# A change to a kernel

A Trainium2 kernel in Tile. Each change is traced through the code before it is run; then its result is given, and at the end why.

## The inputs

From the reference program:

~~~python
D_MODEL = 2048
BATCH = 1
SEQ = 256
DEPTH = 2
D_ATTN = D_MODEL
D_SSM = D_MODEL
D_MIX = D_ATTN + D_SSM
HEAD_DIM = 128
N_HEADS_ATTN = D_ATTN // HEAD_DIM
N_KV_GROUPS = 2
HEADS_PER_GROUP = N_HEADS_ATTN // N_KV_GROUPS
KV_WIDTH = N_KV_GROUPS * HEAD_DIM
CMP_BLOCK = 32
CMP_STRIDE = 16
CMP_RATIO = CMP_BLOCK // CMP_STRIDE
CMP_HIDDEN = 256
SLC_BLOCK = 64
N_SELECT = 16
WINDOW = 512
Q_BLOCK = 128
ROPE_THETA = 10000.0
NEG_INF = -1e30
SEL_FORCED = 1e4
SSM_HEAD_DIM = 64
N_HEADS_SSM = D_SSM // SSM_HEAD_DIM
N_SSM_GROUPS = 8
SSM_HEADS_PER_GROUP = N_HEADS_SSM // N_SSM_GROUPS
D_STATE = 128
CONV_WIDTH = 4
CONV_DIM = D_SSM + 2 * N_SSM_GROUPS * D_STATE
SSD_CHUNK = 256
PROJ_WIDTHS = (D_ATTN, KV_WIDTH, KV_WIDTH, KV_WIDTH, KV_WIDTH, KV_WIDTH, KV_WIDTH,
               3 * N_HEADS_ATTN, D_ATTN, CONV_DIM, N_HEADS_SSM, D_SSM)
D_PROJ = sum(PROJ_WIDTHS)
POS_OFFSET_MAX = 4096
kernel_name = "hymba_nsa_mamba2_hybrid"
_first_inputs = setup_inputs
~~~

The reference program's inputs, by name, type and shape:

~~~text
x: float32 [1, 256, 2048]
positions: int32 [1, 256]
norm_w: float32 [2, 2048]
w_in: float32 [2, 2048, 11856]
cmp_pe_k: float32 [2, 32, 128]
cmp_w1_k: float32 [2, 32, 128, 256]
cmp_w2_k: float32 [2, 256, 128]
cmp_pe_v: float32 [2, 32, 128]
cmp_w1_v: float32 [2, 32, 128, 256]
cmp_w2_v: float32 [2, 256, 128]
conv_w: float32 [2, 4, 4096]
conv_b: float32 [2, 4096]
dt_bias: float32 [2, 32]
a_log: float32 [2, 32]
d_skip: float32 [2, 32]
norm_attn_w: float32 [2, 2048]
norm_ssm_w: float32 [2, 2048]
w_out: float32 [2, 4096, 2048]
final_norm_w: float32 [2048]
~~~

## The kernel

This version passes the check below. Parts that the changes do not touch are left out, as marked.

~~~python
from contextlib import ExitStack
import numpy as np
import concourse.bacc as bacc
import concourse.bass as bass
import concourse.tile as tile
from concourse import mybir
from concourse._compat import with_exitstack
from concourse.bass_utils import run_bass_kernel_spmd
F32 = mybir.dt.float32
F32R = mybir.dt.float32r
I32 = mybir.dt.int32
AF = mybir.ActivationFunctionType
OP = mybir.AluOpType
SEQ, DM, DEPTH = 256, 2048, 2
NK = DM // 128
EPS = 1e-6
NEG = -1e30
O_Q, O_KC, O_VC, O_KS, O_VS, O_KW, O_VW = 0, 2048, 2304, 2560, 2816, 3072, 3328
O_GATE, O_ZA, O_X, O_B, O_C, O_DT, O_ZS = 3584, 3632, 5680, 7728, 8752, 9776, 9808
P_NW, P_CW, P_CB, P_DS, P_NA, P_NS = 0, 16, 144, 176, 192, 208
P_PE, P_DTB, P_AL, P_FN, NP_ = 224, 288, 320, 352, 368
C_ID, C_MK, C_M2, C_CM, C_RV, C_I4, C_IF, C_SG, NC_ = 0, 128, 512, 768, 800, 801, 833, 834, 835
NF = 4
WARM = (1, 2, 1, 1, 1, 1, 1, 0)
WAITS = [1, 0, 0, 4, 0, 2, 0, 0, 0, 2, 0, 2, 0, 0, 0, 1, 1, 2, 0, 0, 0, 1, 1, 0, 3, 3, 2, 2, 0, 2, 1, 1, 2, 1, 0, 1, 1, 1, 1, 4, 3, 1, 1, 3, 4, 0, 1, 0, 0, 4, 4, 2, 2, 0, 1, 2, 0, 2, 2, 0, 1, 1, 1, 3]
EN = 3
ROPE, SINW = 37, 2
W1S, W1N, W1B = 8, 2, 4
def coltiles():
    t = [("gd", 0)]
    for g in range(8):
        t += [("C", g), ("B", g), ("x", 2 * g), ("x", 2 * g + 1), ("z", 2 * g), ("z", 2 * g + 1)]
    t += [("kc", 0), ("kc", 1), ("vc", 0), ("vc", 1)]
    t += [("q", 0), ("q", 1), ("ks", 0), ("kw", 0), ("ks", 1), ("kw", 1)]
    t += [("vs", 0), ("vw", 0), ("vs", 1), ("vw", 1)]
    for p in range(8):
        if p < 7:
            t += [("q", 2 * p + 2), ("q", 2 * p + 3)]
        t += [("za", 2 * p), ("za", 2 * p + 1)]
    return t
COL0 = {"C": O_C, "B": O_B, "x": O_X, "z": O_ZS, "kc": O_KC, "vc": O_VC, "ks": O_KS,
        "kw": O_KW, "vs": O_VS, "vw": O_VW, "q": O_Q, "za": O_ZA}
def items():
    out = []
    n = 0
    s = None
    tiles = coltiles()
    out += [("p",) + t + (hf,) for hf in range(2) for t in tiles[:NF]]
    for kind, i in tiles[NF:]:
        for hf in range(2):
            out.append(("p", kind, i, hf))
            if kind == "kc" and s is None:
                s = 0
            if s is not None:
                s += 1
                while n < 32 and s >= W1S and n < (s - W1S + W1N) // W1N * W1B:
                    out.append(("w", n // 16, n % 16))
                    n += 1
    tail = out[-4:]
    del out[-4:]
    for half in range(2):
        for d in range(NK):
            out += [("o", d, 2 - 2 * half, half), ("o", d, 3 - 2 * half, half)]
            if half == 0 and d == 1:
                out += tail
    return out
ITEMS = items()
WITEMS = [it for it in ITEMS if it[0] != "w"]
NS = len(WITEMS)
NW1 = 32
@with_exitstack
def body(ctx: ExitStack, tc: tile.TileContext, wst, w1, xin, pos, w2, par, con, y):
    nc = tc.nc
    ACT, DVE, PE, POOL = nc.scalar, nc.vector, nc.tensor, nc.gpsimd
    RS, RA = 5, 1
    FIRST = ((0, 256), (256, 512), (512, 1024))
    NR, NH, NL, LH, LL = 5, 4, 4, 2, 2
    pp = ctx.enter_context(tc.tile_pool(name="pp", bufs=1))
    qq = ctx.enter_context(tc.tile_pool(name="qq", bufs=1, space=bass.MemoryType.PSUM))
    dd = ctx.enter_context(tc.tile_pool(name="dd", bufs=1, space=bass.MemoryType.DRAM))
    ctx.enter_context(tc.manual_schedule())
    cnt = [0]
    def sb(shape, tag, dt=F32, bufs=1):
        cnt[0] += 1
        return pp.tile(shape, dt, tag=tag, name=f"{tag}_{cnt[0]}", bufs=bufs)
    def pst(tag, shape=(128, 512), bufs=1):
        cnt[0] += 1
        return qq.tile(list(shape), F32, tag=tag, name=f"p{tag}_{cnt[0]}", bufs=bufs)
    def W(k):
        for _ in range(WAITS[k]):
            yield
    table = [None]
    def act(out, in_, f=AF.Copy, **kw):
        if f in (AF.Ln, AF.Exp) and table[0] != AF.Exp:
            ACT.preload_act_table_set("natural_log_exp_and_others")
            table[0] = AF.Exp
        elif f in (AF.Silu, AF.Sin):
            table[0] = f
        ACT.activation(out, in_, f, **kw)
    def tt(out, a, b, op):
        DVE.tensor_tensor(out, a, b, op=op)
    def stt(out, a, s, b, op0, op1):
        DVE.scalar_tensor_tensor(out, a, s, b, op0=op0, op1=op1)
    def f(ap):
        return ap.bitcast(F32)
    def lo(out, full, hi):
        tt(out, full, f(hi), OP.subtract)
    def mm(out, lhsT, rhs, start, stop):
        PE.matmul(out, lhsT, rhs, start=start, stop=stop, skip_group_check=True)
    def mm3(out, ah, al, bh, bl, start, stop):
        mm(out, ah, bh, start, False)
        mm(out, ah, bl, False, False)
        mm(out, al, bh, False, stop)
    raw, hi_t, lo_t = {}, {}, {}
    state = {"dma": 0, "hi": 0, "lo": 0}
    def pump_dma():
        while state["dma"] < min(state["lo"] + NR, DEPTH * NS):
            d = state["dma"]
            raw[d] = sb([128, 1024], "wr", bufs=NR)
            nc.sync.dma_start(raw[d], wst[d])
            state["dma"] += 1
    def split(i, part=1024):
        while state["hi"] < min(i + LH + 1, DEPTH * NS):
            j = state["hi"]
            state["hi"] += 1
            hi_t[j] = sb([128, 1024], "wh", F32R, bufs=NH)
            for c in range(0, 1024, part):
                act(hi_t[j][:, c:c + part], raw[j][:, c:c + part])
        while state["lo"] < min(i + LL + 1, DEPTH * NS):
            j = state["lo"]
            state["lo"] += 1
            lo_t[j] = sb([128, 1024], "wl", F32R, bufs=NL)
            for c in range(0, 1024, part):
                lo(lo_t[j][:, c:c + part], raw[j][:, c:c + part], hi_t[j][:, c:c + part])
            pump_dma()
    xw = sb([128, NK + NK * SEQ], "xT")
    nw0 = xw[:, 0:NK]
    xT = xw[:, NK:].rearrange("p (a b) -> p a b", a=NK)
    cst = sb([128, NC_], "con")
    prm = sb([128, NP_], "par")
    attn = sb([128, NK, SEQ], "att")
    reg = attn.rearrange("p a b -> p (a b)")
    posi = sb([128, SEQ], "sin").bitcast(I32)
    def pump_one():
        d = state["dma"]
        raw[d] = sb([128, 1024], "wr", bufs=NR)
        nc.sync.dma_start(raw[d], wst[d])
        state["dma"] += 1
    def load_x(a, b):
        c = NK + SEQ * a if a else 0
        nc.sync.dma_start(xw[:, c:NK + SEQ * b], xin[:, c:NK + SEQ * b])
    raw[0] = sb([128, 1024], "wr", bufs=NR)
    state["dma"] = 1
    for a, b in FIRST:
        nc.scalar.dma_start(raw[0][:, a:b], wst[0][:, a:b])
    load_x(0, 1)
    load_x(1, 4)
# ... lines 158 to 163 left out
    pump_one()
    nc.sync.dma_start(prm, par[0])
    nc.sync.dma_start(cst, con)
    pump_dma()
    ident = cst[:, C_ID:C_ID + 128]
    mk3 = cst[:, C_MK:C_MK + 384]
    ones = cst[:, C_MK + 128:C_MK + 256]
# ... lines 171 to 175 left out
    eps = sb([128, 1], "eps")
# ... lines 177 to 179 left out
    sq = [None]
    cosT = sb([128, SEQ], "cos")
    sinT = [None]
    def rope_tables():
        for _ in range(ROPE):
# ... lines 185 to 192 left out
        MG = 12582912.0
# ... lines 194 to 205 left out
        src = ang
# ... lines 207 to 210 left out
        PI = float(np.nextafter(np.float32(np.pi), np.float32(0)))
        DVE.tensor_scalar(r, r, PI, -PI, op0=OP.min, op1=OP.max)
        for _ in range(SINW):
            yield
        act(sn, r, AF.Sin)
        act(ang, r, AF.Sin, scale=0.5)
        yield
        tt(ang, ang, ang, OP.mult)
        yield
        DVE.tensor_scalar(cosT, ang, -2.0, 1.0, op0=OP.mult, op1=OP.add)
        yield
        DVE.tensor_scalar(sn, sn, cst[:, C_SG:C_SG + 1], None, op0=OP.mult)
    one = sb([128, 1], "one", F32R)
    onr = one.to_broadcast([128, 128])
    KT = [sb([128, 2, 2, 272], f"KT{g}", F32R) for g in range(2)]
    VC = [sb([96, 2, 128], f"VC{g}", F32R) for g in range(2)]
    PC = [None]
    for t in KT:
        POOL.memset(f(t[:, :, 0, 256:272]), 0.0)
    hd = sb([128, 2, 128], "hd")
    POOL.memset(hd, 0.0)
    hg = hd.rearrange("p b (g n) -> p b g n", g=2)
    cs = sb([128, 2, 32], "cs")
    dts = sb([128, 2, 32], "dts")
    gates = sb([128, 2, 48], "gates")
    def rms(srcs, n, v, y0, end=False, on=None, w=None):
        ps = pst("t", bufs=2)
        for j, a in enumerate(srcs):
            mm(ps[:, :256], ones if on is None else on, a, j == 0, j == len(srcs) - 1)
        yield from W(w[0]) if w else (None,)
        act(y0, ps[:, :256], AF.Ln, scale=1.0 / n, bias=eps)
        act(y0, y0, AF.Exp, scale=-0.5)
        if end:
            DVE.tensor_scalar(v, ps[:, :256], 1.0 / n, EPS, op0=OP.mult, op1=OP.add)
        else:
            act(v, ps[:, :256], AF.Identity, scale=1.0 / n, bias=eps)
        yield from W(w[1]) if w else (None,)
        stt(v, v, -0.5, y0, OP.mult, OP.mult)
        tt(v, v, y0, OP.mult)
        stt(v, v, 1.5, y0, OP.add, OP.mult)
    def sumsq(x_ap, first):
        if first:
            sq[0] = sb([128, 256], "SQ")
            act(sq[0], x_ap, AF.Square)
        else:
            t = sb([128, 256], "ev")
            act(t, x_ap, AF.Square)
            POOL.tensor_tensor(sq[0], sq[0], t, op=OP.add)
    sides = []
    pending = []
    def tick():
        for s in list(sides):
            try:
                next(s)
            except StopIteration:
                sides.remove(s)
    def after(fn):
        pending.append(fn)
    rr = [None]
    def rmul(dst):
        POOL.tensor_tensor(dst, dst, rr[0], op=OP.mult)
    def evac(ps, dst, mul=True):
        t = sb([128, 256], "ev")
        act(t, ps[:, 256:512])
        tt(dst, ps[:, :256], t, OP.add)
        if mul:
            rmul(dst)
    def scaled(src, wcol, dst):
        act(dst[:, :256], src, scale=wcol)
        stt(dst[:, 256:], src, wcol, f(dst[:, :256]), OP.mult, OP.subtract)
    def rope(u, c, s):
        n = u.shape[-1]
        t = sb([128, 256], "rt")
        t = t[:, :n] if len(u.shape) == 2 else t[:, :u.shape[1] * n].rearrange("p (a b) -> p a b", b=n)
        tt(t[0:64], u[64:128], s[64:128], OP.mult)
        tt(t[64:128], u[0:64], s[0:64], OP.mult)
        tt(u, u, c, OP.mult)
        tt(u, u, t, OP.add)
    wz = sb([128, 512], "za", F32R)
    DVE.memset(f(wz), 0.0)
    pz = pst("b2", (128, 1024))[:, 0:512]
    for _ in range(6):
        mm(pz, wz[:, 0:128], wz, True, True)
    h = [None] * NK
    def make_h(a, b):
        for k in range(a, b):
            h[k] = sb([128, 512], f"h{k}", F32R)
            scaled(xT[:, k], nw0[:, k:k + 1], h[k])
    state["hi"] = state["lo"] = 1
    hi_t[0] = sb([128, 1024], "wh", F32R, bufs=NH)
    lo_t[0] = sb([128, 1024], "wl", F32R, bufs=NL)
    for j, (a, b) in enumerate(FIRST):
        make_h((0, 1, 2)[j], (1, 2, 4)[j])
        act(hi_t[0][:, a:b], raw[0][:, a:b])
        lo(lo_t[0][:, a:b], raw[0][:, a:b], hi_t[0][:, a:b])
    make_h(4, 8)
    split(1 - LH)
    nc.gpsimd.dma_start(posi, bass.AP(tensor=pos.tensor, offset=pos.offset, ap=[[0, 128], [1, SEQ]]))
    xf = xT.rearrange("p a b -> p (a b)")
    def square(c):
        act(reg[:, c:c + 1024], xf[:, c:c + 1024], AF.Square)
    def first_slots(slot):
        if slot < 2:
            make_h(8 + 4 * slot, 12 + 4 * slot)
            square(1024 * slot)
        elif slot == 2:
            square(2048)
            tt(reg[:, 0:1024], reg[:, 0:1024], reg[:, 1024:2048], OP.add)
        elif slot == 3:
            square(3072)
            tt(reg[:, 0:1024], reg[:, 0:1024], reg[:, 2048:3072], OP.add)
        elif slot == 4:
            tt(reg[:, 0:1024], reg[:, 0:1024], reg[:, 3072:4096], OP.add)
            tt(reg[:, 0:512], reg[:, 0:512], reg[:, 512:1024], OP.add)
    sqs = [reg[:, 0:256], reg[:, 256:512]]
    for L in range(DEPTH):
        hn, sn = "hs"[L % 2], "sh"[L % 2]
        nxt = [None] * NK
        ms = [None] * NK
        V = [[None] * 2 for _ in range(2)]
        C = {}
        w1t = []
        def pump_w1(n):
            while len(w1t) < min(n, NW1):
                t = sb([128, 2, 256], "V", bufs=4)
                nc.sync.dma_start(t, w1[L * NW1 + len(w1t)])
                w1t.append(t)
        def gd_side(G):
            while not rr:
                yield
            rmul(G)
# ... lines 342 to 344 left out
            if L == 0:
                sides.append(rope_tables())
            yield from W(28)
            ps = pst("t", bufs=2).rearrange("p (a b) -> p a b", a=4)
            for b in range(2):
                PE.transpose(ps[:, b, :], G[:, b * 128:b * 128 + 128], ident)
            yield from W(29)
            x, e, z, q = (reg[:, 3584 + 64 * j:3648 + 64 * j].rearrange("p (a b) -> p a b", a=2) for j in range(4))
# ... lines 353 to 379 left out
            cT = sb([128, 256], "rt")[0:32]
            act(cT, ps[0:32, :256])
            cum = C["cum"] = dd.tile([32, 256], F32, tag="cum", name=f"cum_{L}", bufs=2)
# ... lines 383 to 395 left out
            DVE.tensor_scalar(gv[:, 0, :, 0], gv[:, 0, :, 0], rv, None, op0=OP.mult)
        def conv_side(U, dst, ct):
            while not rr:
                yield
# ... lines 400 to 410 left out
        def spread_side(g):
            while "cum" not in C:
                yield
            E = C["E", g] = sb([128, 1536], "B", bufs=2).rearrange("p (h l) -> p h l", h=4)
            cum = C["cum"]
            for to, a, b in ((0, 0, 256), (256, 128, 256)):
                src = bass.AP(tensor=cum.tensor, offset=cum.offset + 1024 * g + a,
                              ap=[[0, 128], [256, 4], [1, b - a]])
                nc.sync.dma_start(E[:, :, to:to + b - a], src)
        def ssm_side(g, CV):
# ... lines 421 to 442 left out
            E = C["E", g]
# ... lines 444 to 508 left out
        def build_U(u, g, kv):
            U = C["U", kv]
            pe = prm[:, P_PE + 32 * kv:P_PE + 32 * kv + 32]
            yield from W(43)
            DVE.tensor_copy(U[:, 16:32, g, 15], pe[:, 16:32])
            v = u.rearrange("p (c i) -> p i c", i=16)
            for r in range(2):
                n = 16 - r
                tt(U[:, r * 16:r * 16 + 16, g, 0:n], v[:, :, r:16],
                   pe[:, r * 16:r * 16 + 16, None].to_broadcast([128, 16, n]), OP.add)
        def cmp_side(kv, acc):
            s = sb([128, 256], "uu", bufs=3)
# ... lines 521 to 560 left out
        def k_side(u, g, b):
            yield from W(53)
            rope(u, cosT, sinT[0])
            yield from W(54)
            u = u.rearrange("p (a b) -> p a b", a=2)
            c = slice(128 * b, 128 * b + 128)
            act(KT[g][:, 0, :, c], u)
            yield from W(55)
            lo(KT[g][:, 1, :, c], u, KT[g][:, 0, :, c])
            C["nk"] = C.get("nk", 0) + 1
# ... lines 571 to 583 left out
        def q_side(u, i):
            yield from W(60)
            while C["py"] < 7:
                yield
            Q = C["Q", i] = sb([128, 2, 256], "Q", F32R, bufs=2)
            rope(u, cosT, sinT[0])
            yield from W(61)
            act(Q[:, 0], u)
            yield from W(62)
            lo(Q[:, 1], u, Q[:, 0])
            if i % 2:
                sides.append(att_side(i // 2, (C["Q", i - 1], Q)))
        SC = -float(128 ** -0.5)
        def att_side(p, Q):
# ... lines 598 to 601 left out
            A = sb([128, 1600], "A")
            S = A[:, 64:1600].rearrange("p (h c) -> p h c", h=2)
# ... lines 604 to 606 left out
            def scores(hh):
                s0 = pst("b1")
                for i, (a, b) in enumerate(((0, 0), (0, 1), (1, 0))):
                    mm(s0[:, :272], Q[hh][:, a, 0:128], kt[:, b, 0, :], i == 0, i == 2)
                s1 = pst("b2", (128, 1024))
                for i, (a, b) in enumerate(((0, 0), (0, 1), (1, 0))):
                    mm(s1[:, 0:272], Q[hh][:, a, 128:256], kt[:, b, 0, :], i == 0, i == 2)
                    mm(s1[:, 512:768], Q[hh][:, a, 128:256], kt[:, b, 1, 0:256], i == 0, i == 2)
                return s0, s1.rearrange("p (a b) -> p a b", a=2)
            def views(hh):
                s = S[:, hh]
                return [s[:, 0:128], s[:, 128:256], Sc[:, hh, 0],
                        s[:, 256:512].rearrange("p (a b) -> p a b", a=2),
                        s[:, 512:768].rearrange("p (a b) -> p a b", a=2), Sc[:, hh, 1]]
            def ttr(o, i, m, acc):
                DVE.tensor_tensor_reduce(out=o, in0=i, in1=m, op0=OP.add, op1=OP.min, scale=SC,
                                         scalar=3e38, accum_out=acc)
            def masked(hh, s0, s1):
                v = views(hh)
                ins = [(s0[:, 0:128], m2[:, 1]), (s0[:, 128:256], m2[:, 1]), (s0[:, 256:272], cm[:, 0]),
                       (s1[:, :, 0:128], m2), (s1[:, :, 128:256], m2), (s1[:, 0, 256:272], cm[:, 1])]
                for j, (i, m) in enumerate(ins):
                    ttr(v[j], i, m, nm[:, hh, j // 3, j % 3:j % 3 + 1])
            def expo(hh):
                v = views(hh)
                for j in range(6):
                    act(v[j], v[j], AF.Exp, scale=-1.0, bias=nm[:, hh, j // 3, j % 3:j % 3 + 1],
                        accum_out=sm[:, hh, j // 3, j % 3:j % 3 + 1])
# ... lines 635 to 662 left out
            PH = sb([128, 1536], "B", F32R, bufs=2)
            PL = sb([128, 1536], "B", F32R, bufs=2)
# ... lines 665 to 723 left out
                sq[0] = sb([128, 256], "SQ")
# ... lines 725 to 730 left out
                r = sb([128, 256], "uu", bufs=3)
                yield from rms([sq[0]], DM, r, sb([128, 256], "uu", bufs=3))
# ... lines 733 to 743 left out
                    C["prm"] = sb([128, NP_], "par")
                    nc.gpsimd.dma_start(C["prm"], par[L + 1])
        ma = [None] * NK
        def on_coltile(kind, i, ps):
            if kind == "gd":
                G = sb([128, 512], "za")[:, 0:256]
                evac(ps, G, False)
                sides.append(gd_side(G))
            elif kind in ("C", "B", "x"):
                g = i // 2 if kind == "x" else i
                if kind == "x":
                    assert C.get("cv", -1) >= g - 2
                if kind == "C":
                    if g % 2:
                        t = reg[:, 0:1536]
                    else:
                        if g == 0:
                            C["A"] = sb([128, 1600], "A")
                        t = C["A"][:, 0:1536]
                    C["CV"] = t.rearrange("p (a b) -> p a b", a=6)
                U = sb([128, 256], "uu", bufs=3)
                evac(ps, U, False)
                ct = {"C": 24 + i, "B": 16 + i, "x": i}[kind]
                s = {"C": 0, "B": 1, "x": 2 + i % 2}[kind]
                sides.append(conv_side(U, C["CV"][:, s], ct))
            elif kind == "z":
                evac(ps, C["CV"][:, 4 + i % 2])
                if i % 2:
                    sides.append(ssm_side(i // 2, C["CV"]))
                else:
                    sides.append(spread_side(i // 2))
            elif kind in ("kc", "vc"):
                if i == 0 and kind == "kc":
                    C["w2"] = sb([128, 4, 128], "za")
                    nc.gpsimd.dma_start(C["w2"], w2[L])
                    pump_w1(4)
                    for j, X in ((1, sb([128, 1600], "A")), (0, sb([128, 1536], "B", bufs=2))):
                        C["U", j] = X[:, 0:1024].rearrange("p (r g n) -> p r g n", r=32, g=2)
                u = sb([128, 256], "uu", bufs=3)
                evac(ps, u)
                sides.append(build_U(u, i, int(kind == "vc")))
            elif kind in ("ks", "kw", "vs", "vw"):
                u = sb([128, 256], "uu", bufs=3)
                evac(ps, u)
                sides.append((k_side if kind[0] == "k" else v_side)(u, i, int(kind[1] == "w")))
            elif kind == "q":
                if i == 0:
                    PC[0] = sb([96, 256], "PC", F32R)
                u = sb([128, 256], "uu", bufs=3)
                evac(ps, u)
                sides.append(q_side(u, i))
            elif kind == "za":
                if i % 2 == 0:
                    C["za", i // 2] = sb([128, 512], "za")
                z = C["za", i // 2]
                evac(ps, z[:, 256 * (i % 2):256 * (i % 2) + 256])
                if i % 2:
                    def zs(z=z, p=i // 2):
                        yield from W(63)
                        act(z, z, AF.Silu)
                        C["zs", p] = 1
                    sides.append(zs())
        slot = -1
        acc_of = {}
        for it in ITEMS:
            if it[0] == "w":
                kv, j = it[1], it[2]
                if j == 0:
                    C["acc"] = pst("b2", (128, 1024)) if kv == 0 else pst("o")
                acc = C["acc"]
                U = C["U", kv].rearrange("p r g n -> p r (g n)")
                rw = w1t[16 * kv + j]
                for m in range(2):
                    q = 2 * (j % 2) + m
                    mm(acc[32 * q:32 * q + 32, 0:256], U[:, 2 * j + m], rw[:, m], j < 2, j > 13)
                pump_w1(16 * kv + j + 5)
                if j == 15:
                    sides.append(cmp_side(kv, acc))
                    if kv:
                        C["w1v"] = 1
                continue
            slot += 1
            i = L * NS + slot
            if it[0] == "p":
                first, last = it[3] == 0, it[3] == 1
                src = h[8 * it[3]:8 * it[3] + 8]
            else:
                d, kq = it[1:3]
                first, last = kq % 2 == 0, kq % 2 == 1
                src = ms[8 * kq - 16:8 * kq - 8] if kq >= 2 else ma[8 * kq:8 * kq + 8]
            if first:
                acc_of[it[1:3] if it[0] == "p" else d] = (
                    pst("o") if slot == 1 else pst("b1") if slot == 3 else pst("pj", bufs=2))
            ps = acc_of[it[1:3] if it[0] == "p" else d]
            wh = hi_t[i].rearrange("p (k c) -> p k c", k=8)
            wl = lo_t[i].rearrange("p (k c) -> p k c", k=8)
            final = i == DEPTH * NS - 1
            n = 8 if final else 2 if it[0] == "p" and (L or slot) else 1
            for a in range(0, 8, n):
                for k in range(a, a + n):
                    mm(ps, wh[:, k], src[k], first and k == 0, False)
                for k in range(a, a + n):
                    mm(ps[:, 0:256], wl[:, k], src[k][:, 0:256], False, last and k == 7)
                if L == 0 and slot == 0:
                    for _ in range(WARM[a]):
                        mm(pz, wz[:, 0:128], wz, True, True)
            if slot == 3:
                for fn in pending:
                    fn()
                pending[:] = []
            split(i)
            if slot == 0:
                rr[:] = []
                rt_ = sb([128, 256], "rr")
                rgen = rms(sqs, DM, rt_, sb([128, 256], "uu", bufs=3))
            if L == 0:
                first_slots(slot)
            if slot == (0 if L else RS):
                next(rgen)
            if slot == (1 if L else RS + RA):
                next(rgen)
            if slot == (1 if L else RS + RA + 1):
                for _ in rgen:
                    pass
                rr.append(rt_)
            todo, pending[:] = list(pending), []
            for fn in todo:
                fn()
            tick()
            if last:
                if it[0] == "p":
                    after(lambda kind=it[1], j=it[2], ps=ps: on_coltile(kind, j, ps))
                else:
                    def fin(d=it[1], half=it[3], ps=ps):
                        tt(xT[:, d], xT[:, d], ps[:, 256:512], OP.add)
                        tt(xT[:, d], xT[:, d], ps[:, 0:256], OP.add)
                        if not half:
                            return
                        if d < NK - 1:
                            sumsq(xT[:, d], d == 0)
                        else:
                            t = sb([128, 256], "ev")
                            act(t, xT[:, d], AF.Square)
                            C["sqs"] = [sq[0], t]
                        if L + 1 < DEPTH:
                            nxt[d] = sb([128, 512], f"{sn}{d}", F32R)
                            scaled(xT[:, d], C["prm"][:, P_NW + d:P_NW + d + 1], nxt[d])
                        else:
                            act(xT[:, d], xT[:, d], scale=prm[:, P_FN + d:P_FN + d + 1])
                    after(fin)
        for fn in pending:
            fn()
        pending[:] = []
        while sides:
            tick()
        h, sqs = nxt, C["sqs"]
        if L + 1 < DEPTH:
            prm = C["prm"]
    r = sb([128, 256], "rr")
    for _ in rms(sqs, DM, r, sb([128, 256], "uu", bufs=3), True):
        pass
    for c, n in ((0, 1), (1, 1), (2, 2), (4, 2), (6, 2), (8, 2), (10, 2), (12, 2), (14, 2)):
        eng = POOL if c in (4, 10) else DVE
        x2 = xT[:, c:c + n]
        eng.tensor_tensor(x2, x2, r[:, None, :].to_broadcast([128, n, 256]), op=OP.mult)
        nc.sync.dma_start(y[:, c:c + n], x2)
def constants():
    c = np.zeros((128, NC_), np.float32)
    i = np.arange(128)
    tri = (i[:, None] <= i[None, :]).astype(np.float32)
    c[:, C_ID:C_ID + 128] = np.eye(128)
    c[:, C_MK:C_MK + 128] = tri
    c[:, C_MK + 128:C_MK + 256] = 1.0
    c[:, C_MK + 256:C_MK + 384] = tri
    c[:, C_M2 + 128:C_M2 + 256] = np.where(i[None, :] <= i[:, None], 0.0, NEG)
    for b in range(2):
        t = i + 128 * b
        n = np.arange(16)
        ok = (16 * n[None, :] + 31 <= t[:, None]) & (n[None, :] < 15)
        c[:, C_CM + 16 * b:C_CM + 16 * b + 16] = np.where(ok, 0.0, NEG)
    c[:, C_RV] = i >= 31
    for r in range(128):
        c[r, C_I4 + r % 32] = 1.0
    c[:, C_IF] = np.tile((10000.0 ** (-np.arange(64, dtype=np.float64) / 64)).astype(np.float32), 2)
    c[:, C_SG] = np.where(i < 64, 1.0, -1.0)
    return c
def pack_weights(w_in, w_out):
    out = np.empty((DEPTH * NS, 128, 1024), np.float32)
    for l in range(DEPTH):
        wi = w_in[l].reshape(2, 8, 128, -1)
        wo = w_out[l].reshape(4, 8, 128, -1)
        for n, it in enumerate(WITEMS):
            d3 = out[l * NS + n].reshape(128, 8, 128)
            if it[0] == "p":
                kind, i, hf = it[1:]
                if kind == "gd":
                    d3[:] = 0.0
                    d3[:, :, 0:48] = wi[hf][:, :, O_GATE:O_GATE + 48].transpose(1, 0, 2)
                    d3[:, :, 64:96] = wi[hf][:, :, O_DT:O_DT + 32].transpose(1, 0, 2)
                else:
                    c = COL0[kind] + 128 * i
                    d3[:] = wi[hf][:, :, c:c + 128].transpose(1, 0, 2)
            else:
                d, kq = it[1], it[2]
                d3[:] = wo[kq][:, :, 128 * d:128 * d + 128].transpose(1, 0, 2)
    return out
def pack_w1(w1k, w1v):
    w = np.stack([w1k, w1v], 1).reshape(DEPTH * NW1, 2, 128, 256)
    return np.ascontiguousarray(w.transpose(0, 2, 1, 3))
def cols(v):
    return v.reshape(-1, 128).T
def pack_params(norm_w, pe_k, pe_v, conv_w, conv_b, dt_bias, a_log, d_skip,
                norm_attn_w, norm_ssm_w, final_norm_w):
    p = np.zeros((DEPTH, 128, NP_), np.float32)
    for l in range(DEPTH):
        q = p[l]
        q[:, P_NW:P_NW + 16] = cols(norm_w[l])
        q[:, P_CW:P_CW + 128] = conv_w[l].reshape(4, 32, 128).transpose(2, 1, 0).reshape(128, 128)
        q[:, P_CB:P_CB + 32] = cols(conv_b[l])
        q[:, P_DS:P_DS + 16] = cols(np.repeat(d_skip[l], 64))
        q[:, P_NA:P_NA + 16] = cols(norm_attn_w[l])
        q[:, P_NS:P_NS + 16] = cols(norm_ssm_w[l])
        q[:, P_PE:P_PE + 32] = pe_k[l].T
        q[:, P_PE + 32:P_PE + 64] = pe_v[l].T
        q[:, P_DTB:P_DTB + 32] = dt_bias[l][None, :]
        q[:, P_AL:P_AL + 32] = a_log[l][None, :]
        q[:, P_FN:P_FN + 16] = cols(final_norm_w)
    return p
def layout(x, positions, norm_w, w_in, cmp_pe_k, cmp_w1_k, cmp_w2_k, cmp_pe_v, cmp_w1_v, cmp_w2_v,
           conv_w, conv_b, dt_bias, a_log, d_skip, norm_attn_w, norm_ssm_w, w_out, final_norm_w):
    A = lambda v: np.asarray(v)
    return [
        pack_weights(A(w_in), A(w_out)),
        pack_w1(A(cmp_w1_k), A(cmp_w1_v)),
        np.ascontiguousarray(np.concatenate([
            cols(A(norm_w)[0]), A(x)[0].T.reshape(NK, 128, SEQ).transpose(1, 0, 2).reshape(128, NK * SEQ)], 1)),
        np.ascontiguousarray(A(positions)[0]),
        np.ascontiguousarray(np.stack([A(cmp_w2_k), A(cmp_w2_v)], 1).reshape(DEPTH, 4, 128, 128).transpose(0, 2, 1, 3)),
        pack_params(A(norm_w), A(cmp_pe_k), A(cmp_pe_v), A(conv_w), A(conv_b),
                    A(dt_bias), A(a_log), A(d_skip), A(norm_attn_w), A(norm_ssm_w), A(final_norm_w)),
        constants(),
    ]
_NAMES = ("wst", "w1", "xin", "pos", "w2", "par", "con")
def kernel(**inputs):
    arrays = layout(**inputs)
    nc = bacc.Bacc("TRN2", target_bir_lowering=False, num_devices=1)
    aps = [nc.dram_tensor(n, a.shape, mybir.dt.from_np(a.dtype), kind="ExternalInput").ap()
           for n, a in zip(_NAMES, arrays)]
    y = nc.dram_tensor("y", (128, NK, SEQ), F32, kind="ExternalOutput").ap()
    with tile.TileContext(nc) as tc:
        body(tc, *aps, y)
    if not nc.is_finalized():
        nc.finalize()
    r = run_bass_kernel_spmd(nc, [dict(zip(_NAMES, arrays))], core_ids=[0])
    out = np.asarray(r.results[0]["y"])
    return np.ascontiguousarray(out.transpose(2, 1, 0).reshape(1, SEQ, DM))
~~~

## The check

Each version is built for the chip and then run in the instruction-level simulator with its race detector on. The run must end, and the outputs must be finite and agree with the reference within bounds. A version can fail by a data race, a semaphore race, a deadlock, NaN or inf, wrong values, a read of memory that it has not written, or a refusal by the build. The simulator fills memory that was never written with NaN and refuses most reads of bytes that still belong to an earlier tile. Tile gives a tile its slot at its first write; tiles of one tag take their slots in the order in which the code first writes them, while other ready work may be reordered; a deadlock over slots is found when the kernel is built. The race detector takes semaphore waits and drains, with what follows from them, as order. Queue order serves between TensorE's matmuls and transposes, except in the row-tile case below; on another engine it does not order a compute instruction's write after an earlier compute instruction's read, whatever the distance. It also counts as data races, when nothing orders them, two engines on one PSUM bank and 32-partition quadrant, reads included; two matmuls from different row tiles of one tiling mode into one bank and quadrant; and two Pool instructions in which different Q7 cores both read or both write the same 16 partitions, the cores being counted from each operand's start partition. A wait on an engine's compute instruction covers its earlier compute instructions. Most reads of SBUF or PSUM bytes last written under another tensor's name are refused, padding included.

## Change 1, to the kernel above

~~~diff
--- before.py
+++ after.py
@@ -18,7 +18,7 @@
 O_Q, O_KC, O_VC, O_KS, O_VS, O_KW, O_VW = 0, 2048, 2304, 2560, 2816, 3072, 3328
 O_GATE, O_ZA, O_X, O_B, O_C, O_DT, O_ZS = 3584, 3632, 5680, 7728, 8752, 9776, 9808
 P_NW, P_CW, P_CB, P_DS, P_NA, P_NS = 0, 16, 144, 176, 192, 208
-P_PE, P_DTB, P_AL, P_FN, NP_ = 224, 288, 320, 352, 368
+P_PE, P_DTB, P_AL, NP_ = 224, 288, 320, 352
 C_ID, C_MK, C_M2, C_CM, C_RV, C_I4, C_IF, C_SG, NC_ = 0, 128, 512, 768, 800, 801, 833, 834, 835
 NF = 4
 WARM = (1, 2, 1, 1, 1, 1, 1, 0)
@@ -59,9 +59,9 @@
     tail = out[-4:]
     del out[-4:]
     for half in range(2):
-        for d in range(NK):
-            out += [("o", d, 2 - 2 * half, half), ("o", d, 3 - 2 * half, half)]
-            if half == 0 and d == 1:
+        for cb in range(4):
+            out += [("o", cb, kp, half) for kp in range(8)]
+            if half == 0 and cb == 0:
                 out += tail
     return out
 ITEMS = items()
@@ -69,7 +69,7 @@
 NS = len(WITEMS)
 NW1 = 32
 @with_exitstack
-def body(ctx: ExitStack, tc: tile.TileContext, wst, w1, xin, pos, w2, par, con, y):
+def body(ctx: ExitStack, tc: tile.TileContext, wst, w1, xin, xtk, pos, w2, par, con, fin, y):
     nc = tc.nc
     ACT, DVE, PE, POOL = nc.scalar, nc.vector, nc.tensor, nc.gpsimd
     RS, RA = 5, 1
@@ -133,13 +133,14 @@
             for c in range(0, 1024, part):
                 lo(lo_t[j][:, c:c + part], raw[j][:, c:c + part], hi_t[j][:, c:c + part])
             pump_dma()
-    xw = sb([128, NK + NK * SEQ], "xT")
+    xw = sb([128, NK + NK * SEQ], "att")
     nw0 = xw[:, 0:NK]
-    xT = xw[:, NK:].rearrange("p (a b) -> p a b", a=NK)
+    reg = xw[:, NK:]
+    attn = reg.rearrange("p (a b) -> p a b", a=NK)
+    xt = sb([128, 2, DM], "xT")
+    sqr = xt.rearrange("p a b -> p (a b)")
     cst = sb([128, NC_], "con")
     prm = sb([128, NP_], "par")
-    attn = sb([128, NK, SEQ], "att")
-    reg = attn.rearrange("p a b -> p (a b)")
     posi = sb([128, SEQ], "sin").bitcast(I32)
     def pump_one():
         d = state["dma"]
@@ -233,29 +234,46 @@
     cs = sb([128, 2, 32], "cs")
     dts = sb([128, 2, 32], "dts")
     gates = sb([128, 2, 48], "gates")
-    def rms(srcs, n, v, y0, end=False, on=None, w=None):
+    def rms(srcs, n, v, y0, on=None, w=None):
         ps = pst("t", bufs=2)
         for j, a in enumerate(srcs):
             mm(ps[:, :256], ones if on is None else on, a, j == 0, j == len(srcs) - 1)
         yield from W(w[0]) if w else (None,)
         act(y0, ps[:, :256], AF.Ln, scale=1.0 / n, bias=eps)
         act(y0, y0, AF.Exp, scale=-0.5)
-        if end:
-            DVE.tensor_scalar(v, ps[:, :256], 1.0 / n, EPS, op0=OP.mult, op1=OP.add)
-        else:
-            act(v, ps[:, :256], AF.Identity, scale=1.0 / n, bias=eps)
+        act(v, ps[:, :256], AF.Identity, scale=1.0 / n, bias=eps)
         yield from W(w[1]) if w else (None,)
         stt(v, v, -0.5, y0, OP.mult, OP.mult)
         tt(v, v, y0, OP.mult)
         stt(v, v, 1.5, y0, OP.add, OP.mult)
-    def sumsq(x_ap, first):
-        if first:
-            sq[0] = sb([128, 256], "SQ")
-            act(sq[0], x_ap, AF.Square)
-        else:
-            t = sb([128, 256], "ev")
-            act(t, x_ap, AF.Square)
-            POOL.tensor_tensor(sq[0], sq[0], t, op=OP.add)
+    part = sb([128, 2, 4], "part")
+    def norm(tb, r):
+        b = sb([128, 4], "nrm", bufs=2)
+        tt(b[:, 0:1], part[:, tb, 0:1], part[:, tb, 1:2], OP.add)
+        tt(b[:, 0:1], b[:, 0:1], part[:, tb, 2:3], OP.add)
+        DVE.tensor_scalar(b[:, 0:1], b[:, 0:1], 1.0 / DM, EPS, op0=OP.mult, op1=OP.add)
+        yield
+        e, v, y0 = part[:, tb, 3:4], b[:, 1:2], b[:, 2:3]
+        act(y0, e, AF.Ln, scale=1.0 / DM, bias=b[:, 0:1])
+        act(y0, y0, AF.Exp, scale=-0.5)
+        stt(v, e, 1.0 / DM, b[:, 0:1], OP.mult, OP.add)
+        stt(v, v, -0.5, y0, OP.mult, OP.mult)
+        tt(v, v, y0, OP.mult)
+        stt(r, v, 1.5, y0, OP.add, OP.mult)
+    def spread_norm(dst):
+        r = sb([128, 2], "rt2")
+        gens = [norm(tb, r[:, tb:tb + 1]) for tb in range(2)]
+        for g in gens:
+            next(g)
+        for g in gens:
+            for _ in g:
+                pass
+        yield
+        ps = pst("b2", (128, 1024))
+        for tb in range(2):
+            mm(ps[:, 128 * tb:128 * tb + 128], r[:, tb:tb + 1].to_broadcast([128, 128]), ident, True, True)
+        yield
+        act(dst, ps[:, 0:256])
     sides = []
     pending = []
     def tick():
@@ -295,7 +313,7 @@
     def make_h(a, b):
         for k in range(a, b):
             h[k] = sb([128, 512], f"h{k}", F32R)
-            scaled(xT[:, k], nw0[:, k:k + 1], h[k])
+            scaled(attn[:, k], nw0[:, k:k + 1], h[k])
     state["hi"] = state["lo"] = 1
     hi_t[0] = sb([128, 1024], "wh", F32R, bufs=NH)
     lo_t[0] = sb([128, 1024], "wl", F32R, bufs=NL)
@@ -306,23 +324,22 @@
     make_h(4, 8)
     split(1 - LH)
     nc.gpsimd.dma_start(posi, bass.AP(tensor=pos.tensor, offset=pos.offset, ap=[[0, 128], [1, SEQ]]))
-    xf = xT.rearrange("p a b -> p (a b)")
     def square(c):
-        act(reg[:, c:c + 1024], xf[:, c:c + 1024], AF.Square)
+        act(sqr[:, c:c + 1024], reg[:, c:c + 1024], AF.Square)
     def first_slots(slot):
         if slot < 2:
             make_h(8 + 4 * slot, 12 + 4 * slot)
             square(1024 * slot)
         elif slot == 2:
             square(2048)
-            tt(reg[:, 0:1024], reg[:, 0:1024], reg[:, 1024:2048], OP.add)
+            tt(sqr[:, 0:1024], sqr[:, 0:1024], sqr[:, 1024:2048], OP.add)
         elif slot == 3:
             square(3072)
-            tt(reg[:, 0:1024], reg[:, 0:1024], reg[:, 2048:3072], OP.add)
+            tt(sqr[:, 0:1024], sqr[:, 0:1024], sqr[:, 2048:3072], OP.add)
         elif slot == 4:
-            tt(reg[:, 0:1024], reg[:, 0:1024], reg[:, 3072:4096], OP.add)
-            tt(reg[:, 0:512], reg[:, 0:512], reg[:, 512:1024], OP.add)
-    sqs = [reg[:, 0:256], reg[:, 256:512]]
+            tt(sqr[:, 0:1024], sqr[:, 0:1024], sqr[:, 3072:4096], OP.add)
+            tt(sqr[:, 0:512], sqr[:, 0:512], sqr[:, 512:1024], OP.add)
+    sqs = [sqr[:, 0:256], sqr[:, 256:512]]
     for L in range(DEPTH):
         hn, sn = "hs"[L % 2], "sh"[L % 2]
         nxt = [None] * NK
@@ -803,6 +820,22 @@
                         act(z, z, AF.Silu)
                         C["zs", p] = 1
                     sides.append(zs())
+        def out_norm(tb):
+            r = sb([128, 1], f"rt{tb}")
+            g = norm(tb, r)
+            for _ in g:
+                pass
+            for c in range(4):
+                a = xt[:, tb, 512 * c:512 * c + 512]
+                if c == 3:
+                    stt(a, a, r, fnw[:, 512 * c:512 * c + 512], OP.mult, OP.mult)
+                elif c == 2:
+                    DVE.tensor_scalar(a, a, r, None, op0=OP.mult)
+                else:
+                    act(a, a, scale=r)
+                if c in (1, 2, 3):
+                    b = 0 if c == 1 else 512 * c
+                    nc.sync.dma_start(y[:, tb, b:512 * c + 512], xt[:, tb, b:512 * c + 512])
         slot = -1
         acc_of = {}
         for it in ITEMS:
@@ -827,42 +860,117 @@
             if it[0] == "p":
                 first, last = it[3] == 0, it[3] == 1
                 src = h[8 * it[3]:8 * it[3] + 8]
+            if it[0] == "p":
+                if first:
+                    acc_of[it[1:3]] = pst("o") if slot == 1 else pst("b1") if slot == 3 else pst("pj", bufs=2)
+                ps = acc_of[it[1:3]]
+                wh = hi_t[i].rearrange("p (k c) -> p k c", k=8)
+                wl = lo_t[i].rearrange("p (k c) -> p k c", k=8)
+                n = 2 if L or slot else 1
+                for a in range(0, 8, n):
+                    for k in range(a, a + n):
+                        mm(ps, wh[:, k], src[k], first and k == 0, False)
+                    for k in range(a, a + n):
+                        mm(ps[:, 0:256], wl[:, k], src[k][:, 0:256], False, last and k == 7)
+                    if L == 0 and slot == 0:
+                        for _ in range(WARM[a]):
+                            mm(pz, wz[:, 0:128], wz, True, True)
+                split(i)
             else:
-                d, kq = it[1:3]
-                first, last = kq % 2 == 0, kq % 2 == 1
-                src = ms[8 * kq - 16:8 * kq - 8] if kq >= 2 else ma[8 * kq:8 * kq + 8]
-            if first:
-                acc_of[it[1:3] if it[0] == "p" else d] = (
-                    pst("o") if slot == 1 else pst("b1") if slot == 3 else pst("pj", bufs=2))
-            ps = acc_of[it[1:3] if it[0] == "p" else d]
-            wh = hi_t[i].rearrange("p (k c) -> p k c", k=8)
-            wl = lo_t[i].rearrange("p (k c) -> p k c", k=8)
-            final = i == DEPTH * NS - 1
-            n = 8 if final else 2 if it[0] == "p" and (L or slot) else 1
-            for a in range(0, 8, n):
-                for k in range(a, a + n):
-                    mm(ps, wh[:, k], src[k], first and k == 0, False)
-                for k in range(a, a + n):
-                    mm(ps[:, 0:256], wl[:, k], src[k][:, 0:256], False, last and k == 7)
-                if L == 0 and slot == 0:
-                    for _ in range(WARM[a]):
-                        mm(pz, wz[:, 0:128], wz, True, True)
+                cb, kp, half = it[1:]
+                src = ma if half else ms
+                if kp == 0:
+                    acc_of["o"] = ([pst("o"), pst("b1")] if half and cb % 2 else
+                                   [pst("pj", bufs=2), pst("pj", bufs=2)])
+                ps = acc_of["o"]
+                def block(kq, tb):
+                    j = i + kq - kp
+                    wh = hi_t[j].rearrange("p (k c) -> p k c", k=2)
+                    wl = lo_t[j].rearrange("p (k c) -> p k c", k=2)
+                    t = slice(128 * tb, 128 * tb + 128)
+                    u = slice(256 + 128 * tb, 384 + 128 * tb)
+                    for k in range(2):
+                        q = src[2 * kq + k]
+                        mm(ps[tb], q[:, t], wh[:, k], kq + k == 0, False)
+                        mm(ps[tb], q[:, t], wl[:, k], False, False)
+                        mm(ps[tb], q[:, u], wh[:, k], False, kq == 7 and k == 1)
+                x4 = xt.rearrange("p t (c n) -> p t c n", c=4)
+                def add(tb):
+                    a = x4[:, tb, cb]
+                    tt(a, a, ps[tb], OP.add)
+                    if half:
+                        t = sb([128, 512], "za")
+                        act(t, a, AF.Square, accum_out=part[:, tb, cb:cb + 1])
+                        if L + 1 == DEPTH and cb < 3:
+                            POOL.tensor_tensor(a, a, fnw[:, 512 * cb:512 * cb + 512], op=OP.mult)
+                def turn(cb=cb, nxt=nxt, sn=sn, P=C.get("prm")):
+                    yield
+                    pts = []
+                    for j in range(2):
+                        pt = pst("t", bufs=2)
+                        for d in range(2):
+                            for tb in range(2):
+                                PE.transpose(pt[:, 256 * d + 128 * tb:256 * d + 128 * tb + 128],
+                                             xt[:, tb, 512 * cb + 256 * j + 128 * d:512 * cb + 256 * j + 128 * d + 128],
+                                             ident)
+                        pts.append(pt)
+                    yield
+                    for j in range(4):
+                        d = 4 * cb + j
+                        nxt[d] = sb([128, 512], f"{sn}{d}", F32R)
+                        act(nxt[d][:, :256], pts[j // 2][:, 256 * (j % 2):256 * (j % 2) + 256],
+                            scale=P[:, P_NW + d:P_NW + d + 1])
+                    yield
+                    for j in range(4):
+                        d = 4 * cb + j
+                        stt(nxt[d][:, 256:], pts[j // 2][:, 256 * (j % 2):256 * (j % 2) + 256],
+                            P[:, P_NW + d:P_NW + d + 1], f(nxt[d][:, :256]), OP.mult, OP.subtract)
+                last4 = L + 1 == DEPTH and half and cb == 3 and kp > 3
+                if last4:
+                    if kp == 4:
+                        split(i + 1)
+                        for kq in range(4, 8):
+                            block(kq, 0)
+                            if kq == 4:
+                                split(i + 1)
+                        add(0)
+                        out_norm(0)
+                    block(kp, 1)
+                    if kp == 7:
+                        add(1)
+                        out_norm(1)
+                else:
+                    block(kp, 0)
+                    if kp == 7:
+                        add(0)
+                    block(kp, 1)
+                    split(i)
+                    if kp == 7:
+                        add(1)
+                        if half and L + 1 < DEPTH:
+                            sides.append(turn())
+                if L + 1 == DEPTH and half and cb == 0 and kp == 1:
+                    assert ma[15] is not None
+                    fnw = reg[:, 0:DM]
+                    nc.gpsimd.dma_start(fnw, bass.AP(tensor=fin.tensor, offset=fin.offset, ap=[[0, 128], [1, DM]]))
             if slot == 3:
                 for fn in pending:
                     fn()
                 pending[:] = []
-            split(i)
             if slot == 0:
                 rr[:] = []
                 rt_ = sb([128, 256], "rr")
-                rgen = rms(sqs, DM, rt_, sb([128, 256], "uu", bufs=3))
+                rgen = spread_norm(rt_) if L else rms(sqs, DM, rt_, sb([128, 256], "uu", bufs=3))
             if L == 0:
                 first_slots(slot)
+                if slot >= 20 and slot < 28 and slot % 2 == 0:
+                    c = (slot - 20) // 2
+                    nc.sync.dma_start(xt[:, :, 512 * c:512 * c + 512], xtk[:, :, 512 * c:512 * c + 512])
             if slot == (0 if L else RS):
                 next(rgen)
             if slot == (1 if L else RS + RA):
                 next(rgen)
-            if slot == (1 if L else RS + RA + 1):
+            if slot == (2 if L else RS + RA + 1):
                 for _ in rgen:
                     pass
                 rr.append(rt_)
@@ -870,43 +978,13 @@
             for fn in todo:
                 fn()
             tick()
-            if last:
-                if it[0] == "p":
-                    after(lambda kind=it[1], j=it[2], ps=ps: on_coltile(kind, j, ps))
-                else:
-                    def fin(d=it[1], half=it[3], ps=ps):
-                        tt(xT[:, d], xT[:, d], ps[:, 256:512], OP.add)
-                        tt(xT[:, d], xT[:, d], ps[:, 0:256], OP.add)
-                        if not half:
-                            return
-                        if d < NK - 1:
-                            sumsq(xT[:, d], d == 0)
-                        else:
-                            t = sb([128, 256], "ev")
-                            act(t, xT[:, d], AF.Square)
-                            C["sqs"] = [sq[0], t]
-                        if L + 1 < DEPTH:
-                            nxt[d] = sb([128, 512], f"{sn}{d}", F32R)
-                            scaled(xT[:, d], C["prm"][:, P_NW + d:P_NW + d + 1], nxt[d])
-                        else:
-                            act(xT[:, d], xT[:, d], scale=prm[:, P_FN + d:P_FN + d + 1])
-                    after(fin)
-        for fn in pending:
-            fn()
-        pending[:] = []
-        while sides:
-            tick()
-        h, sqs = nxt, C["sqs"]
+            if it[0] == "p" and last:
+                after(lambda kind=it[1], j=it[2], ps=ps: on_coltile(kind, j, ps))
+        h = nxt
         if L + 1 < DEPTH:
             prm = C["prm"]
-    r = sb([128, 256], "rr")
-    for _ in rms(sqs, DM, r, sb([128, 256], "uu", bufs=3), True):
-        pass
-    for c, n in ((0, 1), (1, 1), (2, 2), (4, 2), (6, 2), (8, 2), (10, 2), (12, 2), (14, 2)):
-        eng = POOL if c in (4, 10) else DVE
-        x2 = xT[:, c:c + n]
-        eng.tensor_tensor(x2, x2, r[:, None, :].to_broadcast([128, n, 256]), op=OP.mult)
-        nc.sync.dma_start(y[:, c:c + n], x2)
+            assert len(sides) == 1
+    assert not sides and not pending
 def constants():
     c = np.zeros((128, NC_), np.float32)
     i = np.arange(128)
@@ -931,7 +1009,7 @@
     out = np.empty((DEPTH * NS, 128, 1024), np.float32)
     for l in range(DEPTH):
         wi = w_in[l].reshape(2, 8, 128, -1)
-        wo = w_out[l].reshape(4, 8, 128, -1)
+        wo = w_out[l].reshape(2, 8, 2, 128, 4, 512)
         for n, it in enumerate(WITEMS):
             d3 = out[l * NS + n].reshape(128, 8, 128)
             if it[0] == "p":
@@ -944,8 +1022,8 @@
                     c = COL0[kind] + 128 * i
                     d3[:] = wi[hf][:, :, c:c + 128].transpose(1, 0, 2)
             else:
-                d, kq = it[1], it[2]
-                d3[:] = wo[kq][:, :, 128 * d:128 * d + 128].transpose(1, 0, 2)
+                cb, kp, half = it[1:]
+                out[l * NS + n].reshape(128, 2, 512)[:] = wo[1 - half, kp, :, :, cb].transpose(1, 0, 2)
     return out
 def pack_w1(w1k, w1v):
     w = np.stack([w1k, w1v], 1).reshape(DEPTH * NW1, 2, 128, 256)
@@ -953,7 +1031,7 @@
 def cols(v):
     return v.reshape(-1, 128).T
 def pack_params(norm_w, pe_k, pe_v, conv_w, conv_b, dt_bias, a_log, d_skip,
-                norm_attn_w, norm_ssm_w, final_norm_w):
+                norm_attn_w, norm_ssm_w):
     p = np.zeros((DEPTH, 128, NP_), np.float32)
     for l in range(DEPTH):
         q = p[l]
@@ -967,7 +1045,6 @@
         q[:, P_PE + 32:P_PE + 64] = pe_v[l].T
         q[:, P_DTB:P_DTB + 32] = dt_bias[l][None, :]
         q[:, P_AL:P_AL + 32] = a_log[l][None, :]
-        q[:, P_FN:P_FN + 16] = cols(final_norm_w)
     return p
 def layout(x, positions, norm_w, w_in, cmp_pe_k, cmp_w1_k, cmp_w2_k, cmp_pe_v, cmp_w1_v, cmp_w2_v,
            conv_w, conv_b, dt_bias, a_log, d_skip, norm_attn_w, norm_ssm_w, w_out, final_norm_w):
@@ -977,23 +1054,25 @@
         pack_w1(A(cmp_w1_k), A(cmp_w1_v)),
         np.ascontiguousarray(np.concatenate([
             cols(A(norm_w)[0]), A(x)[0].T.reshape(NK, 128, SEQ).transpose(1, 0, 2).reshape(128, NK * SEQ)], 1)),
+        np.ascontiguousarray(A(x)[0].reshape(2, 128, DM).transpose(1, 0, 2)),
         np.ascontiguousarray(A(positions)[0]),
         np.ascontiguousarray(np.stack([A(cmp_w2_k), A(cmp_w2_v)], 1).reshape(DEPTH, 4, 128, 128).transpose(0, 2, 1, 3)),
         pack_params(A(norm_w), A(cmp_pe_k), A(cmp_pe_v), A(conv_w), A(conv_b),
-                    A(dt_bias), A(a_log), A(d_skip), A(norm_attn_w), A(norm_ssm_w), A(final_norm_w)),
+                    A(dt_bias), A(a_log), A(d_skip), A(norm_attn_w), A(norm_ssm_w)),
         constants(),
+        np.ascontiguousarray(A(final_norm_w)),
     ]
-_NAMES = ("wst", "w1", "xin", "pos", "w2", "par", "con")
+_NAMES = ("wst", "w1", "xin", "xtk", "pos", "w2", "par", "con", "fin")
 def kernel(**inputs):
     arrays = layout(**inputs)
     nc = bacc.Bacc("TRN2", target_bir_lowering=False, num_devices=1)
     aps = [nc.dram_tensor(n, a.shape, mybir.dt.from_np(a.dtype), kind="ExternalInput").ap()
            for n, a in zip(_NAMES, arrays)]
-    y = nc.dram_tensor("y", (128, NK, SEQ), F32, kind="ExternalOutput").ap()
+    y = nc.dram_tensor("y", (128, 2, DM), F32, kind="ExternalOutput").ap()
     with tile.TileContext(nc) as tc:
         body(tc, *aps, y)
     if not nc.is_finalized():
         nc.finalize()
     r = run_bass_kernel_spmd(nc, [dict(zip(_NAMES, arrays))], core_ids=[0])
     out = np.asarray(r.results[0]["y"])
-    return np.ascontiguousarray(out.transpose(2, 1, 0).reshape(1, SEQ, DM))
+    return np.ascontiguousarray(out.transpose(1, 0, 2).reshape(1, SEQ, DM))
~~~

### Trace

1. The diff in its order.
 - `P_FN` goes and `NP_` becomes 352. The output items become `("o", cb, kp, half)`, 8 slots per 512-column block, with `tail` after cb 0.
 - x^T moves to tag `att` (4112 floats). `xt` [128,2,2048] takes tag `xT`, and `sqr` is a view of it.
 - `rms` loses `end`, and `sumsq` goes. New: `part`, `norm` (`nrm`, bufs 2), `spread_norm` (`rt2`, PSUM `b2`), `out_norm` (`rt0`, `rt1`).
 - `square` and `first_slots` write `sqr`.
 - The slot body splits. The "o" branch takes two `pj` tiles (or `o` and `b1`) and adds `block`, `add`, `turn`, `last4` and the `fnw` load. The xtk DMAs come at slots 20 to 26.
 - `fin`, the side drain and the final multiply go. Host packing and the y layout change.

2. Packing. `wo` is (2,8,2,128,4,512). `wo[1 - half, kp, :, :, cb]` is (2,128,512), transposed to (128,2,512), so row block 2·kp+k meets `src[2 * kq + k]`. Half 0 takes the rows from 2048 on and `ms`; half 1 takes `ma`. There are 64 output slots, as before. y is [128,2,DM], and `transpose(1, 0, 2)` gives tokens in order. These agree.

3. Matmul shapes and flags. lhsT is `q[:, t]` [128,128] and rhs is `wh[:, k]` [128,512], filling one bank. Start is set only at kq=0, k=0; stop only on the last product at kq=7, k=1. `ps[0]` and `ps[1]` are different banks, so the two interleaved groups do not clear each other's bits; the Trainium skill (PSUM) states the clearing per bank and quadrant. The products are hi·hi, hi·lo and lo·hi. This closes.

4. Does moving x^T into the `att` tile lose it early? `make_h(12, 16)` reads it at slot 1 and `square(3072)` at slot 3. `gd_side` waits for `rr`, filled at slot 7, before it touches `reg`. `sqs` in `sqr` is read by `rms` at slot 5, and the xtk DMAs overwrite `xt` from slot 20. All 2048 columns for both tb are loaded by slot 26, before the first `add`. Closed by those slot numbers.

5. `norm` adds parts 0, 1 and 2, scales, adds EPS, and brings in part 3 as e/DM; the Newton step is the old one. `spread_norm` multiplies broadcast r by `ident`, which gives r[n] in every partition. Its stages run at L=1 slots 0, 1 and 2, and `rr` is filled at slot 2, before the first evac. Correct.

6. `turn` for cb=3 of L=0 is appended in the last slot and ticked there to its first yield. In L=1, slot 0 transposes, slot 1 writes hi and slot 2 writes lo. h[12..15] are first sliced at slot 4 (hf=1). Block j, d of `pt` is feature 512cb+256j+128d, which matches `d = 4 * cb + j`. Earlier turns have ended, so `len(sides) == 1` holds if the hidden sides are finished.

7. `last4`. At kp=4, `split(i + 1)` brings hi and lo up to i+3. With four buffers, i+2 and i+3 take the slots of i-2 and i-1, whose `block` calls are already issued. `block(kq, 0)` reads i..i+3 and `block(kp, 1)` reads i. No slot is taken before its readers are issued.

8. `fnw` overwrites `reg[:, 0:DM]` by DMA at half 1, cb 0, kp 1. The assert on `ma[15]` guards the attention work, and the first read is in `add` at kp=7. Whether `att_side` for p=7 ends in the 24 slots left after the tail (28 before) rests on lines left out.

9. `pj` tiles around the change from "p" to "o". Tag `pj` has bufs=2. Take the item before cb 0: the list ends ..., za12, za13, with za14 and za15 cut off as `tail`. In the slot of (za,13,hf 1) `last` is true, and `after(lambda ... on_coltile(...))` queues the evacuation. It runs in the next slot at `for fn in todo`. So after that slot za12's buffer is free (evacuated in za13's first slot), and za13's buffer still has readers not yet issued.

10. The next slot is ("o", 0, 0, 0). It takes `[pst("pj", bufs=2), pst("pj", bufs=2)]`, since `half and cb % 2` is false. `block(kp, 0)` first writes the first tile in za12's old buffer. `block(kp, 1)` then first writes the second tile, for which only za13's buffer remains. Only after that, after `split(i)`, does `todo` run `evac(ps, z[...])`: `act(t, ps[:, 256:512])` and `tt(dst, ps[:, :256], t, ...)` on za13's tile.

11. Does some line flush `pending` first? The only early flush is `if slot == 3`, and it too stands after the matmuls. In the old code this slot took one `pj` tile, so the other buffer could hold the pending result for one slot. Two tiles taken at once remove that spare.

12. Could the evacuation overtake? Its data come from matmuls already issued, and the ACT and DVE work ahead of it is only `split(i)`, whose buffers were released by earlier blocks. At run time the engines alone would not form a cycle. But the kernel runs under `tc.manual_schedule()`, whose name says that the order written is kept. The first write at `block(0, 1)` then needs a release that depends on two accesses written later. In that order the allocation cannot be met, and the build would report a slot deadlock. If the builder lets the ready ACT and DVE work go ahead, the place is only a stall.

13. Does it recur? After the tail, za15's evacuation is pending when cb 1 kp 0 takes two `pj` tiles: the same again. Between blocks cb and cb+1, both `add` calls are issued in the kp=7 slot, so those changes are clean. Half 1 with odd cb uses `o` and `b1`, last read before cb 1 by attention code that is done by then if `ma` is complete, and before cb 3 by cb 1's `add` calls. L=1 slot 0 takes one `pj`, already added.

14. Remaining operands. `tt(a, a, ps[tb], OP.add)` has one PSUM input; the POOL multiply is SBUF only; `turn` reads PSUM by ACT and DVE on tracked tiles. New SBUF tiles are a few dozen bytes. None of these fails.

15. Weighing. Arithmetic, layouts and lifetimes of `xt`, `reg` and `part` hold. The one pattern found is the second `pj` tile at cb 0 kp 0 of L=0, first written while the pending evacuation of za13 is still to be issued, and the same again at cb 1 kp 0 with za15's. The forecast is a deadlock over slots at build; the doubt is how far the builder reorders under the manual schedule.

Verdict before the run: it deadlocks (chance of passing: 32 in 100).

### Result

The version passed the check. It also gave the right result on a Trainium2 chip.

## Why change 1 passed

A near version deadlocked:

~~~text
DeadlockException: Deadlock detected!
Tile h12_1923_11351 (needed by I-11353, InstActivation from kernel.py::99) is waiting for a slot of tag 'h12' of pool 'pp' (bufs=1); all of that tag's slots are held by h12_1414_8241.
Tile wr_1927_11375 (needed by I-11376, InstDMACopy from kernel.py::120) is waiting for a slot of tag 'wr' of pool 'pp' (bufs=5); all of that tag's slots are held by wr_1893_11205, wr_1898_11239, wr_1903_11271, wr_1907_11302, wr_1913_11330.
If the tiles on a line above must be live at the same time, raise bufs= for their tag or give some of them another tag.
  line 1072, in kernel: with tile.TileContext(nc) as tc:
~~~

From that version to this one:

~~~diff
--- before.py
+++ after.py
@@ -904,5 +904,5 @@
                         if L + 1 == DEPTH and cb < 3:
                             POOL.tensor_tensor(a, a, fnw[:, 512 * cb:512 * cb + 512], op=OP.mult)
-                def turn(cb=cb, nxt=nxt, P=C.get("prm")):
+                def turn(cb=cb, nxt=nxt, sn=sn, P=C.get("prm")):
                     yield
                     pts = []
~~~

The place most easily broken is the last `turn` of layer 0. It is appended at cb 3, kp 7, ticked there to its first yield, and creates its tiles at slot 1 of layer 1, after `hn, sn = "hs"[L % 2], "sh"[L % 2]` has changed `sn` from "s" to "h". The signature `turn(cb=cb, nxt=nxt, sn=sn, P=C.get("prm"))` freezes "s" at definition, so `nxt[12]` to `nxt[15]` take tags s12 to s15, like the twelve before them.

The near version lacks only `sn=sn`. Python then looks the name up late, and those four tiles take h12 to h15. The message fits: `h12_1923_11351`, needed by an InstActivation, waits for h12 (bufs=1), held by `h12_1414_8241`. The holder is likely layer 1's `h[12]`, which later projection slots still read. The waiter is likely a layer 1 `ms` tile; the lines that create it are left out. The `wr` line is likely the knock-on: raw weights pile up behind the stalled work.

The rule, from the check's statement and the message, is that a one-slot tag must be released before its next tile is first written. The old `fin` also used `sn`, but it was protected: `for fn in pending` and `while sides` drained the work before `L` advanced. The change removed that drain. The version passed the simulator and, separately, gave the right result on the chip.

The trace in hindsight. Steps 9 to 11 are true as a reading of the code; the deadlock concluded in step 12 and forecast in step 15 is false. The order described is real: `block(kp, 1)` writes the second `pj` tile before za13's evacuation is issued in the code. Step 12 then took `tc.manual_schedule()` by its name as a ban on letting ready work proceed. The check states that other ready work may be reordered. The evacuation, `act(t, ps[:, 256:512])` and `tt(dst, ps[:, :256], t, OP.add)`, is on ACT and DVE and needs only matmuls already issued. Step 12 found no engine cycle itself, so the place is at most a PE wait. The recurrence at cb 1 in step 13 is real too, and is likewise at most a wait.

Step 6 visited the true risk and missed it. It noted that `turn` is created in layer 0 and resumes in layer 1, but never asked which outer names it reads after that. `sb([128, 512], f"{sn}{d}", F32R)` beside `hn, sn = "hs"[L % 2], "sh"[L % 2]` shows that the default argument carries the case.

To carry over. When a change lets a generator or callback outlive its loop iteration, list each outer name it reads after a yield, tag strings included, and check that those the next iteration rebinds, where the old value is the one needed, are bound at definition. A slot wait is a deadlock only if the releasing work itself depends on the waiter, for instance through data, another slot or an engine's queue, not merely because it stands later in the code.
